# A change to a kernel

A Trainium2 kernel in Tile for eight cores. Each change is traced through the code before it is run; then its result is given, and at the end why.

## The inputs

From the reference program:

~~~python
D_MODEL = 1024
BATCH = 1
SEQ = 512
DEPTH = 1
CHUNK = 64
HEAD_DIM = 64
A_HEADS = 8
A_LEFT_CHUNKS = 8
A_BAND = (A_LEFT_CHUNKS + 1) * CHUNK
A_MAX_REL = 128
B_Q_HEADS = 8
B_KV_HEADS = 2
B_GROUP = B_Q_HEADS // B_KV_HEADS
B_WINDOW = 128
B_BAND_CHUNKS = B_WINDOW // CHUNK
B_BAND = B_BAND_CHUNKS * CHUNK
D_A = A_HEADS * HEAD_DIM
D_BQ = B_Q_HEADS * HEAD_DIM
D_BKV = B_KV_HEADS * HEAD_DIM
N_BRANCH = 2
D_IN = 3 * D_A + D_BQ + 2 * D_BKV + N_BRANCH * D_MODEL
D_FF = ((8 * D_MODEL // 3 + 255) // 256) * 256
ROPE_THETA = 10000.0
RMS_EPS = 1e-6
FFN_RES = 0.5
NEG_INF = -1e30
kernel_name = "hybrid_chunked_relbias_swa_sink_macaron"
_drawn_inputs = setup_float32
def setup_float32(seed: int = 0) -> dict:
    key = jax.random.key(0)
    ks = jax.random.split(key, 16)
    f32 = jnp.float32
    def w(k, shape, fan_in):
        return jax.random.normal(k, shape, f32) * (fan_in ** -0.5)
    def gain(k):
        return 1.0 + 0.02 * jax.random.normal(k, (DEPTH, D_MODEL), f32)
    return {
        "x": jax.random.normal(ks[0], (BATCH, SEQ, D_MODEL), f32),
        "g_ffn1": gain(ks[1]),
        "w_ffn1_gu": w(ks[2], (DEPTH, D_MODEL, 2 * D_FF), D_MODEL),
        "w_ffn1_down": w(ks[3], (DEPTH, D_FF, D_MODEL), D_FF),
        "g_mix": gain(ks[4]),
        "w_in": w(ks[5], (DEPTH, D_MODEL, D_IN), D_MODEL),
        "a_rel_bias": 0.5 * jax.random.normal(ks[6], (DEPTH, A_HEADS, 2 * A_MAX_REL + 1), f32),
        "b_sinks": jax.random.normal(ks[7], (DEPTH, B_Q_HEADS), f32),
        "w_branch_a": w(ks[8], (DEPTH, D_A, D_MODEL), D_A),
        "w_branch_b": w(ks[9], (DEPTH, D_BQ, D_MODEL), D_BQ),
        "w_out": w(ks[10], (DEPTH, D_MODEL, D_MODEL), D_MODEL),
        "g_ffn2": gain(ks[11]),
        "w_ffn2_gu": w(ks[12], (DEPTH, D_MODEL, 2 * D_FF), D_MODEL),
        "w_ffn2_down": w(ks[13], (DEPTH, D_FF, D_MODEL), D_FF),
        "g_final": 1.0 + 0.02 * jax.random.normal(ks[14], (D_MODEL,), f32),
    }
def setup_float32(seed=0):
    import zlib
    import numpy as np
    out = dict(_drawn_inputs(seed))
    spreads = {}
    factors = {'g_ffn1': 6.101, 'g_mix': 8.0, 'b_sinks': 8.0, 'g_ffn2': 7.181, 'g_final': 2.873}
    for name, (base, spread) in spreads.items():
        noise = np.random.default_rng([zlib.crc32(name.encode()), seed]).standard_normal(out[name].shape)
        drawn = base * np.exp(spread * noise) if base else spread * noise
        out[name] = __import__('jax').numpy.asarray(drawn.astype(out[name].dtype))
    for name, factor in factors.items():
        out[name] = (out[name] * factor).astype(out[name].dtype)
    return out
def setup_inputs():
    return {k: jnp.asarray(v).astype(jnp.bfloat16) for k, v in setup_float32(0).items()}
~~~

## The kernel

This version passes the check below.

~~~python
import numpy as np
import concourse.bass as bass
import concourse.tile as tile
from concourse import mybir
BF = mybir.dt.bfloat16
F16 = mybir.dt.float16
F32 = mybir.dt.float32
I32 = mybir.dt.int32
AF = mybir.ActivationFunctionType
AL = mybir.AluOpType
GROUPS = [list(range(8))]
CORES = ("core_a", "core_b", "hbm")
D, S, HB = 1024, 512, 256
FF, FC = 2816, 352
NEG = -1e30
RSQRT_MAGIC = 1597463007.0
PS_SCALE = 1.0 / 16.0
def input_shard_spec():
    return {
        "w_ffn1_down": (None, CORES, None),
        "w_ffn2_down": (None, CORES, None),
        "a_rel_bias": (None, CORES, None),
        "b_sinks": (None, CORES),
        "w_branch_a": (None, None, CORES),
        "w_branch_b": (None, None, CORES),
        "w_out": (None, CORES, None),
    }
TP, TC, TS, TE = 0, 64, 64 + 512, 64 + 1024
def _tables():
    t = np.zeros((128, TE + 32), np.float32)
    for i in range(32):
        t[64 + i + 32, TP + i] = -1.0
        t[64 + i, TP + i + 32] = 1.0
    inv = 10000.0 ** (-np.arange(32, dtype=np.float32) / 32)
    ang = np.arange(512, dtype=np.float32)[None, :] * inv[:, None].astype(np.float32)
    t[64:96, TC:TC + 512] = np.cos(ang)
    t[96:128, TC:TC + 512] = np.cos(ang)
    t[64:96, TS:TS + 512] = np.sin(ang)
    t[96:128, TS:TS + 512] = np.sin(ang)
    for p in range(128):
        t[p, TE + p % 32] = 1.0
    return t.astype(np.float16)
def kernel(tc, ins, outs):
    nc = tc.nc
    out = outs[0]
    x = ins["x"]
    tab_d = nc.inline_tensor(_tables(), name="const_tables")
    with (
        tc.sbuf_pool(name="cst", bufs=1) as cst,
        tc.sbuf_pool(name="big", bufs=1) as big,
        tc.sbuf_pool(name="wk", bufs=2) as wk,
        tc.psum_pool(name="ps", bufs=8) as ps,
        tc.tile_pool(name="dr", bufs=1, space=bass.MemoryType.DRAM) as dr,
    ):
        pid = nc.sync.partition_id()
        def bank(shape=(128, 512), dt=F32):
            return ps.tile(list(shape), dt, name="bk", tag="bk")
        P2 = range(2)
        a2a_src = [[[big.tile([128, 8, 4, 32], F16, name=f"as{s}{h}{p}") for p in P2] for h in P2] for s in range(3)]
        a2a_dst = [[[big.tile([128, 8, 128], F16, name=f"ad{s}{h}{p}") for p in (P2 if s + h < 3 else (0,))] for h in P2] for s in range(3)]
        ag_src = [[[cst.tile([128, 4, 32], F16, name=f"gs{s}{h}{p}") for p in P2] for h in P2] for s in range(2)]
        ag_dst = [[[big.tile([128, 8, 128], F16, name=f"gd{s}{h}{p}") for p in P2] for h in P2] for s in range(2)]
        r_src = [[cst.tile([128, 32], F32, name=f"rs{s}{h}") for h in P2] for s in range(2)]
        r_dst = [[big.tile([128, 8, 32], F32, name=f"rd{s}{h}") for h in P2] for s in range(2)]
        o_src = [cst.tile([128, 256], F16, name=f"os{h}") for h in P2]
        o_dst = [big.tile([128, 8, 256], F16, name=f"od{h}") for h in P2]
        y_src = [cst.tile([128, 256], BF, name=f"ys{h}") for h in P2]
        y_dst = [big.tile([128, 8, 256], BF, name=f"yd{h}") for h in P2]
        tail_dst = [big.tile([128, 8, 64], F16, name=f"adt{p}") for p in P2]
        shared = [t[:] for t in tail_dst] + [t[:] for g in (a2a_dst + ag_dst) for l in g for t in l] + [t[:] for g in (r_dst + [o_dst, y_dst]) for t in g]
        with tc.collective(replica_groups=GROUPS, shared_outs=shared, sems=32) as cc, tc.manual_schedule():
            sem_i = [0]
            def exch(dst, src, **kw):
                sem = cc.sems[sem_i[0]]
                sem_i[0] += 1
                inc = cc.remote_dma_broadcast_einops(dst, src, remote_sem=sem, **kw)
                cc.wait_inc(sem, inc, acquire=[dst])
            gl1 = cst.tile([8, 128], BF, name="gl1")
            gl = cst.tile([24, 128], BF, name="gl")
            sinkb = cst.tile([128, 1], BF, name="sinkb")
            x_sb = [big.tile([128, D], BF, name=f"x{t}") for t in range(4)]
            xr = x[0].rearrange("(t p) d -> p t d", p=128)
            for t in P2:
                nc.scalar.dma_start(out=x_sb[t][:, 0:512], in_=xr[:, t, 0:512])
            nc.scalar.dma_start(out=gl1[:], in_=ins["g_ffn1"][0].rearrange("(k p) -> k p", p=128))
            nc.scalar.preload_act_table(AF.Silu)
            def hold(dma, inst):
                tc.add_manual_dep(dma.ins, inst.ins.name, mybir.DependencyInfo(mybir.DependencyClass.Sync, mybir.DependencyReason.DATA), reason="pace")
            class GU:
                def __init__(self, w, tiles, rest):
                    self.v = w[0].rearrange("(k p) (e f) -> p k e f", p=128, e=2)
                    self.t, self.r = tiles, rest
                def load(self, c, after=None):
                    for e in P2:
                        d = nc.sync.dma_start(out=self.t[c][:, :, e, :], in_=self.v[:, 2 * c:2 * c + 2, e, bass.ds(pid * FC, 256)])
                        if after is not None:
                            hold(d, after)
                def load_rest(self, after=None):
                    for e in P2:
                        d = nc.sync.dma_start(out=self.r[:, :, e, :], in_=self.v[:, :, e, bass.ds(pid * FC + 256, FC - 256)])
                        if after is not None:
                            hold(d, after)
                def w(self, k, e, j, n):
                    if j == 2:
                        return self.r[:, k, e, :]
                    return self.t[k // 2][:, k % 2, e, j * 128:j * 128 + n]
            wdn_t = big.tile([128, 3, D], BF, name="wdn")
            def load_dn(w, after=None):
                wt = wdn_t
                for p in P2:
                    cs = slice(p * 512, p * 512 + 512)
                    for d in (
                        nc.sync.dma_start(out=wt[:, 0:2, cs], in_=w[0, 0:256, cs].rearrange("(k p) n -> p k n", p=128)),
                        nc.sync.dma_start(out=wt[0:96, 2, cs], in_=w[0, 256:352, cs]),
                    ):
                        if after is not None:
                            hold(d, after)
                return wt
            wgu_t = [big.tile([128, 2, 2, 256], BF, name=f"wgu{c}") for c in range(4)]
            wgr_t = big.tile([128, 8, 2, FC - 256], BF, name="wgr")
            w1 = GU(ins["w_ffn1_gu"], wgu_t, wgr_t)
            w2 = GU(ins["w_ffn2_gu"], wgu_t, wgr_t)
            w1.load(0)
            for t in P2:
                nc.sync.dma_start(out=x_sb[t][:, 512:1024], in_=xr[:, t, 512:1024])
            for c in (1, 2, 3):
                w1.load(c)
            w1.load_rest()
            for t in (2, 3):
                nc.sync.dma_start(out=x_sb[t][:], in_=xr[:, t, :])
            wd1 = load_dn(ins["w_ffn1_down"])
            xo = cst.tile([64, D], BF, name="xo")
            xv = x[0].rearrange("(h r i) d -> h r i d", h=2, r=8)
            for h in P2:
                nc.sync.dma_start(out=xo[h * 32:(h + 1) * 32, :], in_=xv[h, bass.ds(pid, 1), :, :])
            for i, nm in enumerate(("g_mix", "g_ffn2")):
                nc.sync.dma_start(out=gl[i * 8:(i + 1) * 8, :], in_=ins[nm][0].rearrange("(k p) -> k p", p=128))
            nc.sync.dma_start(out=gl[16:24, :], in_=ins["g_final"].rearrange("(k p) -> k p", p=128))
            nc.sync.dma_start(out=sinkb[:], in_=ins["b_sinks"][0:1, 0:1].to_broadcast([128, 1]))
            win = [big.tile([128, 8, 128], BF, name=f"win{i}") for i in range(5)]
            wv = ins["w_in"][0].rearrange("(k p) n -> p k n", p=128)
            kvh = pid // 4
            def load_win(i, after=None):
                pieces = {
                    0: ((0, 64, pid * 64), (64, 64, pid * 64 + 1536)),
                    1: ((0, 64, pid * 64 + 512), (64, 64, kvh * 64 + 2048)),
                    2: ((0, 64, pid * 64 + 1024), (64, 64, kvh * 64 + 2176)),
                    3: ((0, 128, pid * 128 + 2304),),
                    4: ((0, 128, pid * 128 + 3328),),
                }[i]
                for off, n, src in pieces:
                    d = nc.sync.dma_start(out=win[i][:, :, off:off + n], in_=wv[:, :, bass.ds(src, n)])
                    if after is not None:
                        hold(d, after)
            load_win(0)
            tab = cst.tile([128, TE + 32], F16, name="tab")
            nc.sync.dma_start(out=tab[:], in_=tab_d[:, :])
            perm = tab[64:128, TP:TP + 64]
            sel = tab[:, TE:TE + 32]
            cos, sin = tab[64:128, TC:TC + 512], tab[64:128, TS:TS + 512]
            rb = ins["a_rel_bias"]
            rext = dr.tile([1, 640], BF, name="rext")
            r0 = rb[0, 0:1, 256:257]
            rx = lambda a, ap: bass.AP(rext[:].tensor, rext[0:1, a:a + 1].offset, ap)
            nc.sync.dma_start(out=rext[:, 0:256], in_=rb[0, 0:1, 1:257])
            nc.sync.dma_start(out=rx(256, [[1, 384], [1, 1]]), in_=bass.AP(r0.tensor, r0.offset, [[0, 384], [1, 1]]))
            btr = cst.tile([128, 512], BF, name="btr")
            identb = cst.tile([128, 128], BF, name="identb")
            ident = cst.tile([128, 128], F16, name="ident")
            identf = cst.tile([128, 128], F32, name="identf")
            ones = cst.tile([128, 128], BF, name="ones")
            onesf = cst.tile([128, 128], F32, name="onesf")
            nc.gpsimd.memset(ones[:], 1.0)
            nc.gpsimd.affine_select(out=identb[:], in_=ones[:], compare_op=AL.is_equal, fill=0.0, base=0, pattern=[[-1, 128]], channel_multiplier=1)
            warm = cst.tile([128, 512], BF, name="warm")
            nc.vector.memset(warm[:], 0.0)
            nc.vector.memset(onesf[:], 1.0)
            nc.vector.tensor_copy(out=ident[:], in_=identb[:])
            nc.vector.tensor_copy(out=identf[:], in_=identb[:])
            maskb = cst.tile([128, 256], BF, name="maskb")
            nc.vector.memset(maskb[:], 0.0)
            nc.vector.memset(maskb[:, 0:64], NEG)
            nc.vector.memset(maskb[64:128, 64:128], NEG)
            nc.vector.memset(maskb[0:64, 192:256], NEG)
            def keep_warm(n):
                t = bank()
                for _ in range(n):
                    nc.tensor.matmul(t[:], warm[:, 0:128], warm[:], start=True, stop=True)
            keep_warm(6)
            gt1 = cst.tile([128, 8], F32, name="gt1")
            gt = cst.tile([128, 24], F32, name="gt")
            def gcol(i, p):
                return gt[:, (i - 1) * 8 + 4 * p:(i - 1) * 8 + 4 * p + 4].unsqueeze(2).to_broadcast([128, 4, 32])
            def rsqrt_steps(y_ap, ss_ap, shape):
                xm = wk.tile(shape, F32, name="xm")
                y = wk.tile(shape, F32, name="ry")
                a = wk.tile(shape, F32, name="ra")
                v = nc.vector
                al = 64.0 / 9.0
                return [
                    lambda: v.tensor_scalar(out=xm[:], in0=ss_ap, scalar1=al / D, scalar2=al * 1e-6, op0=AL.mult, op1=AL.add),
                    lambda: v.tensor_scalar(out=y[:].bitcast(I32), in0=xm[:].bitcast(I32), scalar1=-0.5, scalar2=RSQRT_MAGIC, op0=AL.mult, op1=AL.add),
                    lambda: v.tensor_tensor(out=a[:], in0=y[:], in1=y[:], op=AL.mult),
                    lambda: v.tensor_tensor(out=xm[:], in0=a[:], in1=xm[:], op=AL.mult),
                    lambda: v.scalar_tensor_tensor(out=a[:], in0=xm[:], scalar=-10.0 / 3.0, in1=xm[:], op0=AL.add, op1=AL.mult),
                    lambda: v.scalar_tensor_tensor(out=y_ap, in0=a[:], scalar=5.0, in1=y[:], op0=AL.add, op1=AL.mult),
                ]
            def run(*fs):
                r = None
                for f in fs:
                    r = f()
                return r
            xT = [big.tile([128, 8, HB], F16, name=f"xT{h}") for h in P2]
            Rx = [big.tile([128, HB], F32, name=f"Rx{h}") for h in P2]
            def x_transpose(h, c):
                nb = 4 if h == 0 and c == 0 else 2
                tps = [bank((128, 4 // nb, 256), BF) for _ in range(nb)]
                for j in range(4):
                    for t in P2:
                        k = 4 * c + j
                        nc.tensor.transpose(tps[j % nb][:, j // nb, t * 128:(t + 1) * 128], x_sb[2 * h + t][:, k * 128:(k + 1) * 128], identb[:])
                def ev(j):
                    k = 4 * c + j
                    src = tps[j % nb][:, j // nb, :]
                    if j % 2 == 0:
                        nc.vector.tensor_scalar(out=xT[h][:, k, :], in0=src, scalar1=gt1[:, k:k + 1], scalar2=None, op0=AL.mult)
                    else:
                        nc.scalar.activation(xT[h][:, k, :], src, AF.Copy, scale=gt1[:, k:k + 1])
                return [lambda j=j: ev(j) for j in range(4)]
            def x_squares(h, t, eng=None, c=None):
                if xss[h] is None:
                    xss[h] = wk.tile([128, 4], F32, name="ssx")
                junk = wk.tile([128, D], BF, name="junk", tag="sb")
                cs = slice(0, D) if c is None else slice(c * 512, c * 512 + 512)
                acc = xss[h][:, (0 if c is None else 2 * c) + t:(0 if c is None else 2 * c) + t + 1]
                xa = x_sb[2 * h + t][:, cs]
                if eng is not None:
                    nc.vector.tensor_tensor_reduce(out=junk[:, cs], in0=xa, in1=xa, scale=1.0, scalar=0.0, op0=AL.mult, op1=AL.add, accum_out=acc)
                else:
                    nc.scalar.activation(junk[:, cs], xa, AF.Square, accum_out=acc)
            xss = [None, None]
            def x_newton(h):
                rs = wk.tile([128, 2], F32, name="rsx")
                st = rsqrt_steps(rs[:], xss[h][:, 0:2], [128, 2])
                if h == 0:
                    st.insert(0, lambda: nc.vector.tensor_tensor(out=xss[h][:, 0:2], in0=xss[h][:, 0:2], in1=xss[h][:, 2:4], op=AL.add))
                return rs, st
            def x_diag(rs):
                hi = wk.tile([128, 2, 128], BF, name="dgh")
                lo = wk.tile([128, 2, 128], BF, name="dgl")
                for t in P2:
                    nc.vector.tensor_scalar(out=hi[:, t, :], in0=identb[:], scalar1=rs[:, t:t + 1], scalar2=None, op0=AL.mult)
                for t in P2:
                    nc.vector.scalar_tensor_tensor(out=lo[:, t, :], in0=identb[:], scalar=rs[:, t:t + 1], in1=hi[:, t, :], op0=AL.mult, op1=AL.subtract)
                return hi, lo
            def x_scale_bcast(h, dg):
                rp = bank()
                for i in P2:
                    nc.tensor.matmul(rp[:, 0:256], ones[:], dg[i][:].rearrange("p a b -> p (a b)"), start=i == 0, stop=i == 1)
                if h == 0:
                    nc.vector.tensor_copy(out=Rx[h][:], in_=rp[:, 0:256])
                else:
                    nc.scalar.copy(Rx[h][:], rp[:, 0:256])
            def ffn_mm(wgu, j, e, uT, ks, tile_=None):
                n = min(128, FC - j * 128)
                t = bank() if tile_ is None else tile_
                for k in ks:
                    nc.tensor.matmul(t[0:n, 0:HB], wgu.w(k, e, j, n), uT(k), start=k == 0, stop=k == 7)
                return t
            def act_tile():
                return [wk.tile([128, HB], F16, name=f"act{j}") for j in range(3)]
            def ffn_ev(g, u, j, R, act, sr_eng=None):
                n = min(128, FC - j * 128)
                gn = wk.tile([128, HB], F32, name="gn")
                sg = wk.tile([128, HB], F32, name="sg")
                sr = wk.tile([128, HB], F32, name="sr")
                def f_gn():
                    nc.vector.tensor_tensor(out=gn[0:n], in0=g[0:n, 0:HB], in1=R[0:n], op=AL.mult)
                    nc.scalar.activation(sg[0:n], gn[0:n], AF.Silu)
                def f_sr():
                    (sr_eng or nc.vector).tensor_tensor(out=sr[0:n], in0=sg[0:n], in1=R[0:n], op=AL.mult)
                def f_act():
                    return nc.vector.tensor_tensor(out=act[j][0:n], in0=u[0:n, 0:HB], in1=sr[0:n], op=AL.mult)
                return f_gn, f_sr, f_act
            def send_a2a(s, h, p):
                exch(a2a_dst[s][h][p][:], a2a_src[s][h][p][:].rearrange("p s k i -> p s (k i)"), rearrange="R p S f -> S p R f")
            def ffn_down(s, h, p, wdn, act, weave=(), hook=None, at=8, send=True):
                ts = [bank() for _ in range(4)]
                if p == 0:
                    order = [(kt, j) for kt in range(3) for j in range(4)]
                else:
                    order = [(kt, j) for j in range(4) for kt in range(3)]
                for i, (kt, j) in enumerate(order):
                    if i == at and hook is not None:
                        hook()
                    n = min(128, FC - kt * 128)
                    nc.tensor.matmul(ts[j][:, 0:HB], wdn[0:n, kt, (4 * p + j) * 128:(4 * p + j + 1) * 128], act[kt][0:n], start=kt == 0, stop=kt == 2)
                src = a2a_src[s][h][p]
                weave = list(weave)
                for j in range(4):
                    o, i = src[:, :, j, :], ts[j][:, 0:HB].rearrange("p (s i) -> p s i", s=8)
                    if j % 2:
                        for _ in range(3):
                            if weave:
                                weave.pop(0)()
                        last = nc.vector.tensor_scalar(out=o, in0=i, scalar1=PS_SCALE, scalar2=None, op0=AL.mult)
                    else:
                        nc.scalar.activation(o, i, AF.Copy, scale=PS_SCALE)
                run(*weave)
                if send:
                    send_a2a(s, h, p)
                return last
            hT = [[cst.tile([128, 4, 32], F32, name=f"hT{h}{p}") for p in P2] for h in P2]
            sqs = {}
            def tree(s, h, p, pe=False, eng=None):
                res = 0.5 if s == 1 else 0.5 / PS_SCALE
                r = a2a_dst[s][h][p]
                hf = hT[h][p][:].rearrange("p k i -> p (k i)")
                v = nc.vector
                if pe:
                    t3 = bank()
                    for k in range(8):
                        nc.tensor.matmul(t3[:, 0:128], ident[:], r[:, k, :], start=k == 0, stop=k == 7)
                    steps = []
                else:
                    t1 = wk.tile([128, 4, 128], F16, name="t1")
                    t2 = wk.tile([128, 2, 128], F16, name="t2")
                    t3 = wk.tile([128, 128], F32, name="t3")
                    te = eng or v
                    steps = [
                        lambda: te.tensor_tensor(out=t1[:], in0=r[:, 0:4, :], in1=r[:, 4:8, :], op=AL.add),
                        lambda: te.tensor_tensor(out=t2[:], in0=t1[:, 0:2, :], in1=t1[:, 2:4, :], op=AL.add),
                        lambda: te.tensor_tensor(out=t3[:], in0=t2[:, 0, :], in1=t2[:, 1, :], op=AL.add),
                    ]
                sq = wk.tile([128, 4, 32], BF, name=f"sq{p}")
                sqs[(s, h, p)] = sq
                def f_h():
                    i = v.scalar_tensor_tensor(out=hf, in0=t3[:, 0:128], scalar=res, in1=hf, op0=AL.mult, op1=AL.add)
                    nc.scalar.activation(sq[:].rearrange("p k i -> p (k i)"), hf, AF.Square)
                    return i
                def f_ag():
                    i = v.tensor_tensor(out=ag_src[s][h][p][:], in0=hT[h][p][:], in1=gcol(s + 1, p), op=AL.mult)
                    exch(ag_dst[s][h][p][:], ag_src[s][h][p][:].rearrange("p k i -> p (k i)"), repeat="R p f -> S p R f")
                    return i
                steps.append(f_h)
                if s < 2:
                    steps.append(f_ag)
                return steps
            def sums(s, h):
                ss = bank()
                for k in range(8):
                    nc.tensor.matmul(ss[:, 0:32], ones[:], sqs[(s, h, k // 4)][:, k % 4, :], start=k == 0, stop=k == 7)
                return ss
            def newton(s, h, ss):
                st = rsqrt_steps(r_src[s][h][:], ss[:, 0:32], [128, 32])
                def f_send():
                    i = st[-1]()
                    exch(r_dst[s][h][:], r_src[s][h][:], repeat="R p f -> S p R f")
                    return i
                return st[:-1] + [f_send]
            def R_of(s, h):
                return r_dst[s][h][:].rearrange("p r i -> p (r i)")
            def gathered(s, h):
                return lambda k: ag_dst[s][h][k // 4][:, :, (k % 4) * 32:(k % 4 + 1) * 32]
            QK = [big.tile([128, 2, HB], F16, name=f"QK{h}") for h in P2]
            QKB = [big.tile([128, 2, HB], F16, name=f"QKB{h}") for h in P2]
            V = [big.tile([128, 2, 128], F16, name=f"V{h}") for h in P2]
            gate = [[None, None], [None, None]]
            def w_mm(h, i, t=None, ks=range(8)):
                t = bank() if t is None else t
                u = gathered(0, h)
                for k in ks:
                    nc.tensor.matmul(t[:, 0:HB], win[i][:, k, :], u(k), start=k == 0, stop=k == 7)
                return t
            def qk_ev(h, q, k):
                return [
                    (lambda i=i, t=t: nc.vector.tensor_tensor(out=QK[h][:, i, :], in0=t[:, 0:HB], in1=R_of(0, h), op=AL.mult))
                    for i, t in ((0, q), (1, k))
                ]
            def rope_mul(h):
                hs = slice(h * HB, (h + 1) * HB)
                qc = wk.tile([128, 2, HB], F16, name="qc")
                qs = wk.tile([128, 2, HB], F16, name="qs")
                nc.vector.tensor_tensor(out=qc[64:128], in0=QK[h][64:128], in1=cos[:, hs].unsqueeze(1).to_broadcast([64, 2, HB]), op=AL.mult)
                nc.vector.tensor_tensor(out=qs[64:128], in0=QK[h][64:128], in1=sin[:, hs].unsqueeze(1).to_broadcast([64, 2, HB]), op=AL.mult)
                return qc, qs
            def rope_mm(h, qc, qs, mid):
                t = bank()
                nc.tensor.matmul(t[64:128, :], ident[64:128, 64:128], qc[64:128].rearrange("p a b -> p (a b)"), start=True, stop=False)
                mid()
                nc.tensor.matmul(t[64:128, :], perm, qs[64:128].rearrange("p a b -> p (a b)"), start=False, stop=True)
                nc.scalar.copy(QKB[h][64:128].rearrange("p a b -> p (a b)"), t[64:128, :])
            def v_ev(h, t):
                vts = wk.tile([128, HB], F16, name="vts")
                nc.vector.tensor_tensor(out=vts[:], in0=t[:, 0:HB], in1=R_of(0, h), op=AL.mult)
                return vts
            def v_tr(h, vts):
                vp = bank((128, 2, 128), F16)
                for j in P2:
                    nc.tensor.transpose(vp[:, j, :], vts[:, j * 128:(j + 1) * 128], ident[:])
                nc.scalar.copy(V[h][:], vp[:])
            def gate_ev(h, e, t):
                gn = wk.tile([128, HB], F32, name="gn")
                gt_t = cst.tile([128, HB], F16, name=f"gate{h}{e}")
                nc.vector.tensor_tensor(out=gn[:], in0=t[:, 0:HB], in1=R_of(0, h), op=AL.mult)
                nc.scalar.activation(gt_t[:], gn[:], AF.Tanh, scale=0.5)
                gate[h][e] = gt_t
            nsink = cst.tile([128, 1], F32, name="nsink")
            bt = cst.tile([128, 512], BF, name="bt")
            sbB = [cst.tile([128, 257], F32, name=f"sbB{t}") for t in range(4)]
            def attn_consts():
                nc.vector.tensor_scalar(out=nsink[:], in0=sinkb[:], scalar1=-1.0, scalar2=None, op0=AL.mult)
                for t in range(4):
                    n = 128 if t == 0 else 256
                    nc.vector.tensor_copy(out=sbB[t][:, n:n + 1], in_=nsink[:])
                bl = btr[:, 511:512]
                nc.vector.tensor_scalar(out=bt[:], in0=bass.AP(bl.tensor, bl.offset, [list(bl.ap[0]), [-1, 512]]), scalar1=8.0, scalar2=None, op0=AL.mult)
                nc.vector.memset(bt[0:64, 448:512], NEG)
            class Unit:
                def __init__(self, t, br):
                    self.t, self.br, self.h = t, br, t // 2
                    self.k0 = 0 if br == 0 else max(0, t - 1)
                    self.nk = t + 1 - self.k0
                    self.n = self.nk * 128
                def s(self):
                    src = QK if self.br == 0 else QKB
                    pr = slice(self.br * 64, self.br * 64 + 64)
                    self.sp = bank()
                    qs = slice((self.t % 2) * 128, (self.t % 2) * 128 + 128)
                    kt = self.k0
                    while kt <= self.t:
                        hh = kt // 2
                        ke = min(self.t + 1, 2 * hh + 2)
                        nc.tensor.matmul(self.sp[:, (kt - self.k0) * 128:(ke - self.k0) * 128], src[self.h][pr, 0, qs], src[hh][pr, 1, (kt % 2) * 128:(kt % 2) * 128 + (ke - kt) * 128], start=True, stop=True)
                        kt = ke
                def mx(self):
                    n = self.n
                    self.nm = wk.tile([128, 1], F32, name=f"nm{self.br}")
                    if self.br == 0:
                        self.sb = wk.tile([128, 512], F32, name="sb", tag="sb")
                        b_ap = bt[:, 512 - n:512]
                    else:
                        self.sb = sbB[self.t]
                        b_ap = maskb[:, 256 - n:256]
                    nc.vector.tensor_tensor_reduce(out=self.sb[:, 0:n], in0=self.sp[:, 0:n], in1=b_ap, scale=-0.125, scalar=(3e38 if self.br == 0 else nsink[:]), op0=AL.add, op1=AL.min, accum_out=self.nm[:])
                def ex(self):
                    n = self.n + self.br
                    self.p = wk.tile([128, 513], F16, name=f"p{self.br}")
                    self.sm = wk.tile([128, 1], F32, name=f"sm{self.br}")
                    return nc.scalar.activation(self.p[:, 0:n], self.sb[:, 0:n], AF.Exp, bias=self.nm[:], scale=-1.0, accum_out=self.sm[:])
                def nr(self, pre=None, mid=None):
                    if pre is not None:
                        pre()
                    rc = wk.tile([128, 1], F32, name=f"rc{self.br}")
                    self.pn = wk.tile([128, 512], F16, name=f"pn{self.br}")
                    nc.vector.reciprocal(out=rc[:], in_=self.sm[:])
                    if mid is not None:
                        mid()
                    nc.vector.tensor_scalar(out=self.pn[:, 0:self.n], in0=self.p[:, 0:self.n], scalar1=rc[:], scalar2=None, op0=AL.mult)
                def tr(self, eng):
                    pt = bank((128, 4, 128), F16)
                    for j in range(self.nk):
                        nc.tensor.transpose(pt[:, j, :], self.pn[:, j * 128:(j + 1) * 128], ident[:])
                    self.pts = wk.tile([128, 4, 128], F16, name=f"pts{self.br}")
                    if eng is nc.scalar:
                        eng.copy(self.pts[:, 0:self.nk, :], pt[:, 0:self.nk, :])
                    else:
                        eng.tensor_copy(out=self.pts[:, 0:self.nk, :], in_=pt[:, 0:self.nk, :])
                def pv(self, o, j):
                    pr = slice(self.br * 64, self.br * 64 + 64)
                    tl = self.t % 2
                    kt = self.k0 + j
                    nc.tensor.matmul(o[pr, tl * 128:(tl + 1) * 128], V[kt // 2][:, kt % 2, self.br * 64:self.br * 64 + 64], self.pts[:, j, :], start=j == 0, stop=j == self.nk - 1)
            def pv_all(h):
                o = bank()
                la = [(A[t], j) for t in (2 * h, 2 * h + 1) for j in range(A[t].nk)]
                lb = [(B[t], j) for t in (2 * h, 2 * h + 1) for j in range(B[t].nk)]
                d = max(0, len(la) - len(lb))
                for un, j in la[:d]:
                    un.pv(o, j)
                la = la[d:]
                for i in range(max(len(la), len(lb))):
                    for l in (la, lb):
                        if i < len(l):
                            l[i][0].pv(o, l[i][1])
                return o
            def attn_out(h, o):
                i = nc.scalar.copy(o_src[h][:], o[:, 0:HB])
                exch(o_dst[h][:], o_src[h][:], repeat="R p f -> S p R f")
                return i
            def branch_mm(h, mid=None):
                g = o_dst[h]
                ya, yb = bank(), bank()
                for r in range(8):
                    if r == 4 and mid is not None:
                        mid()
                    nc.tensor.matmul(ya[:, 0:HB], wbr[0:64, r, :], g[0:64, r, :], start=r == 0, stop=r == 7)
                    nc.tensor.matmul(yb[:, 0:HB], wbr[64:128, r, :], g[64:128, r, :], start=r == 0, stop=r == 7)
                ma = wk.tile([128, HB], F16, name="ma")
                mb = wk.tile([128, HB], F16, name="mb")
                mg = wk.tile([128, HB], F16, name="mg")
                return mg, [
                    lambda: nc.vector.scalar_tensor_tensor(out=ma[:], in0=gate[h][0][:], scalar=1.0, in1=ya[:, 0:HB], op0=AL.add, op1=AL.mult),
                    lambda: nc.vector.scalar_tensor_tensor(out=mb[:], in0=gate[h][1][:], scalar=1.0, in1=yb[:, 0:HB], op0=AL.add, op1=AL.mult),
                    lambda: nc.vector.tensor_tensor(out=mg[:], in0=ma[:], in1=mb[:], op=AL.add),
                ]
            def w_out(h, mg):
                tiles = []
                for q in range(4):
                    t = bank((128, 2, HB))
                    for j in P2:
                        nc.tensor.matmul(t[:, j, :], wo[:, (2 * q + j) * 128:(2 * q + j + 1) * 128], mg[:], start=True, stop=True)
                    tiles.append(t)
                done = []
                def ev():
                    p = len(done)
                    src = a2a_src[1][h][p]
                    for q in P2:
                        o = src[:, :, 2 * q:2 * q + 2, :].rearrange("p s j i -> p j s i")
                        i = tiles[2 * p + q][:].rearrange("p j (s i) -> p j s i", s=8)
                        if q:
                            last = nc.vector.tensor_copy(out=o, in_=i)
                        else:
                            nc.scalar.copy(o, i)
                    send_a2a(1, h, p)
                    done.append(last)
                    return last
                return ev
            def final_hg(h, p):
                hg = wk.tile([128, 4, 32], F16, name=f"hgf{p}")
                nc.vector.tensor_tensor(out=hg[:], in0=hT[h][p][:], in1=gcol(3, p), op=AL.mult)
                return hg
            def final_t(tp, p, hg):
                for kk in range(4):
                    k = 4 * p + kk
                    q = k // 2
                    nc.tensor.transpose(tp[32 * q:32 * q + 32, (k % 2) * 128:(k % 2) * 128 + 128], hg[:, kk, :], ident[:], tile_position=(0, 32 * q))
            def final_ss(ss):
                junk = wk.tile([128, 32], F32, name="junk2")
                ssc = wk.tile([128, 1], F32, name="ssc")
                nc.vector.tensor_tensor_reduce(out=junk[:], in0=ss[:, 0:32], in1=sel, scale=1.0, scalar=0.0, op0=AL.mult, op1=AL.add, accum_out=ssc[:])
                return ssc
            def final_o(h, tp, rs):
                nc.vector.tensor_scalar(out=y_src[h][:], in0=tp[:], scalar1=rs[:], scalar2=None, op0=AL.mult)
            def final_send(h):
                n = 128 if h == 0 else 32
                for p in range(128 // n):
                    pr = slice(n * p, n * p + n)
                    exch(y_dst[h][pr], y_src[h][pr], repeat="R p f -> S p R f")
            def store(h, after=None):
                for q in range(4):
                    d = (nc.scalar if h and q % 2 else nc.sync).dma_start(out=out[0, h * HB:(h + 1) * HB, q * 256:(q + 1) * 256].rearrange("(r p) d -> p r d", p=32), in_=y_dst[h][32 * q:32 * q + 32])
                    if after is not None:
                        hold(d, after)
            xh = [(lambda k: xT[0][:, k, :]), (lambda k: xT[1][:, k, :])]
            gt_ps = bank((128, 8), BF)
            nc.tensor.transpose(gt_ps[:], gl1[:], identb[0:8, 0:8])
            nc.vector.tensor_copy(out=gt1[:], in_=gt_ps[:])
            x_squares(0, 0, None, 0)
            x_squares(0, 1, None, 0)
            for ev in x_transpose(0, 0):
                ev()
            gu_ = [[bank(), bank()], [bank(), bank()]]
            def f1_step(c, js=P2):
                for j in js:
                    for e in P2:
                        ffn_mm(w1, j, e, xh[0], (2 * c, 2 * c + 1), gu_[j][e])
            f1_step(0)
            x_squares(0, 0, None, 1)
            x_squares(0, 1, nc.vector, 1)
            rs0, st = x_newton(0)
            evs = x_transpose(0, 1)
            run(*st[0:2], evs[0], evs[1], evs[2], evs[3], *st[2:])
            f1_step(1)
            dg = x_diag(rs0)
            f1_step(2)
            f1_step(3, (0,))
            ffn_mm(w1, 1, 0, xh[0], (6, 7), gu_[1][0])
            x_scale_bcast(0, dg)
            ffn_mm(w1, 1, 1, xh[0], (6, 7), gu_[1][1])
            act = act_tile()
            g = ffn_mm(w1, 2, 0, xh[0], range(8))
            u = ffn_mm(w1, 2, 1, xh[0], range(8))
            gn0, sr0, ac0 = ffn_ev(gu_[0][0], gu_[0][1], 0, Rx[0], act)
            gn1, sr1, ac1 = ffn_ev(gu_[1][0], gu_[1][1], 1, Rx[0], act, nc.gpsimd)
            gn2, sr2, ac2 = ffn_ev(g, u, 2, Rx[0], act)
            run(gn0, gn1, sr0, sr1, gn2, ac0, sr2, ac1, ac2)
            x_squares(1, 0)
            x_squares(1, 1)
            for ev in x_transpose(1, 0) + x_transpose(1, 1):
                ev()
            rs1, st = x_newton(1)
            l0 = ffn_down(0, 0, 0, wd1, act, st)
            dg1 = x_diag(rs1)
            load_win(1, l0)
            nc.sync.dma_start(out=btr[:], in_=rx(0, [[1, 128], [1, 512]]))
            gt_ps = bank((128, 24), BF)
            nc.tensor.transpose(gt_ps[:], gl[:], identb[0:24, 0:24])
            xop = bank((128, 8, 64), BF)
            for k in range(8):
                nc.tensor.transpose(xop[:, k, :], xo[:, k * 128:(k + 1) * 128], identb[0:64, 0:64])
            nc.vector.tensor_copy(out=gt[:], in_=gt_ps[:])
            l1 = ffn_down(0, 0, 1, wd1, act)
            x_scale_bcast(1, dg1)
            for h in P2:
                for p in P2:
                    nc.vector.tensor_copy(out=hT[h][p][:], in_=xop[:, 4 * p:4 * p + 4, h * 32:(h + 1) * 32])
            load_win(2, l1)
            def gu(wgu, j, uT, R, act, mid=None, eng=None):
                g = ffn_mm(wgu, j, 0, uT, range(8))
                r = mid() if mid is not None else None
                u = ffn_mm(wgu, j, 1, uT, range(8))
                return ffn_ev(g, u, j, R, act, eng) + ((r,) if mid is not None else ())
            act = act_tile()
            gn, sr, ac = gu(w1, 0, xh[1], Rx[1], act, None, nc.gpsimd)
            t = tree(0, 0, 0)
            run(t[0], gn, t[1], t[2], sr, t[3], t[4], ac)
            attn_consts()
            identq = cst.tile([128, 128], F32, name="identq")
            epsf = cst.tile([128, 1], F32, name="epsf")
            nhalf = cst.tile([128, 1], F32, name="nhalf")
            nc.gpsimd.memset(nhalf[:], -0.5)
            nc.gpsimd.memset(epsf[:], 4e-6 * PS_SCALE * PS_SCALE)
            nc.gpsimd.tensor_scalar(out=identq[:], in0=identf[:], scalar1=2.0 * PS_SCALE, scalar2=None, op0=AL.mult)
            gn, sr, ac = gu(w1, 1, xh[1], Rx[1], act, None, nc.gpsimd)
            t = tree(0, 0, 1)
            run(t[0], gn, t[1], t[2], sr, t[3])
            hold_a = t[4]()
            ac1 = ac
            gn, sr, ac = gu(w1, 2, xh[1], Rx[1], act)
            q = w_mm(0, 0, None, range(4))
            n = newton(0, 0, sums(0, 0))
            gn()
            ac1()
            nc.scalar.preload_act_table(AF.Exp)
            run(*n[0:3], sr, n[3], ac, n[4])
            n[5]()
            load_win(3, hold_a)
            k = w_mm(0, 1, None, range(4))
            load_win(4, ffn_down(0, 1, 0, wd1, act))
            w_mm(0, 0, q, range(4, 8))
            w_mm(0, 1, k, range(4, 8))
            run(*qk_ev(0, q, k))
            qc, qs = rope_mul(0)
            i = ffn_down(0, 1, 1, wd1, act)
            wbr = big.tile([128, 8, 128], BF, name="wbr")
            wo = big.tile([128, D], BF, name="wo")
            hold(nc.sync.dma_start(out=wbr[0:64, :, :], in_=ins["w_branch_a"][0].rearrange("(r k) n -> k r n", k=64)), i)
            nc.sync.dma_start(out=wbr[64:128, :, :], in_=ins["w_branch_b"][0].rearrange("(r k) n -> k r n", k=64))
            A = [Unit(t, 0) for t in range(4)]
            B = [Unit(t, 1) for t in range(4)]
            rope_mm(0, qc, qs, lambda: run(A[0].s, A[1].s))
            A[0].mx()
            A[0].ex()
            A[1].mx()
            A[1].ex()
            run(*tree(0, 1, 0, True))
            A[0].nr()
            B[0].s()
            B[1].s()
            B[0].mx()
            B[0].ex()
            B[1].mx()
            B[1].ex()
            A[1].nr()
            v = w_mm(0, 2)
            vts = v_ev(0, v)
            i = run(*tree(0, 1, 1, True))
            w2.load(0, i)
            A[0].tr(nc.scalar)
            A[1].tr(nc.scalar)
            v_tr(0, vts)
            B[0].nr()
            B[1].nr()
            ga = w_mm(0, 3, None, range(4))
            nt = newton(0, 1, sums(0, 1))
            run(nt[0])
            B[0].tr(nc.vector)
            B[1].tr(nc.scalar)
            w_mm(0, 3, ga, range(4, 8))
            run(*nt[1:])
            o = pv_all(0)
            i = attn_out(0, o)
            hold(nc.sync.dma_start(out=wo[:], in_=ins["w_out"][0]), i)
            w2.load(1)
            w2.load(2)
            w2.load_rest()
            gate_ev(0, 0, ga)
            q1 = w_mm(1, 0)
            k1 = w_mm(1, 1)
            gb = w_mm(0, 4)
            run(*qk_ev(1, q1, k1))
            gate_ev(0, 1, gb)
            qc, qs = rope_mul(1)
            mg, ops = branch_mm(0)
            rope_mm(1, qc, qs, lambda: run(A[2].s, A[3].s))
            run(*ops)
            A[2].mx()
            v1 = w_mm(1, 2, None, range(4))
            w0 = w_out(0, mg)
            w0()
            A[2].ex()
            w2.load(3, w0())
            A[3].mx()
            A[3].ex()
            B[2].s()
            B[3].s()
            w_mm(1, 2, v1, range(4, 8))
            B[2].mx()
            B[2].ex()
            B[3].mx()
            B[3].ex()
            A[2].nr()
            A[3].nr()
            t0 = tree(1, 0, 0, False, nc.gpsimd)
            run(*t0[0:3])
            ga = w_mm(1, 3)
            gb = w_mm(1, 4, None, range(4))
            t1 = tree(1, 0, 1, True)
            vts = v_ev(1, v1)
            t1[0]()
            B[2].nr(None, t1[1])
            B[3].nr()
            A[2].tr(nc.scalar)
            A[3].tr(nc.scalar)
            v_tr(1, vts)
            w_mm(1, 4, gb, range(4, 8))
            B[2].tr(nc.vector)
            B[3].tr(nc.scalar)
            run(*t0[3:5])
            o = pv_all(1)
            attn_out(1, o)
            act = act_tile()
            uT, R = gathered(1, 0), R_of(1, 0)
            gu0 = [bank(), bank()]
            for k in (4, 5, 6, 7):
                nc.tensor.matmul(gu0[0][:, 0:HB], w2.w(k, 0, 0, 128), uT(k), start=k == 4, stop=False)
            nt = newton(1, 0, sums(1, 0))
            i = run(*nt)
            for k in (4, 5, 6, 7):
                nc.tensor.matmul(gu0[1][:, 0:HB], w2.w(k, 1, 0, 128), uT(k), start=k == 4, stop=False)
            wd2 = load_dn(ins["w_ffn2_down"], i)
            nc.scalar.preload_act_table(AF.Silu)
            gate_ev(1, 0, ga)
            gate_ev(1, 1, gb)
            for e in P2:
                for k in range(4):
                    nc.tensor.matmul(gu0[e][:, 0:HB], w2.w(k, e, 0, 128), uT(k), start=False, stop=k == 3)
            gn, sr, ac = ffn_ev(gu0[0], gu0[1], 0, R, act)
            gn()
            mg, ops = branch_mm(1)
            run(sr, *ops, ac)
            g1 = ffn_mm(w2, 1, 0, uT, range(8))
            w1o = w_out(1, mg)
            gn, sr, ac = ffn_ev(g1, ffn_mm(w2, 1, 1, uT, range(8)), 1, R, act)
            gn()
            w1o()
            w1o()
            run(sr, ac)
            gn, sr, ac = gu(w2, 2, uT, R, act, None, nc.gpsimd)
            t0 = tree(1, 1, 0)
            run(gn, sr, *t0[0:4], ac, t0[4])
            ffn_down(2, 0, 0, wd2, act, (), lambda: run(*tree(1, 1, 1, True)), 8, False)
            ffn_down(2, 0, 1, wd2, act, (), lambda: run(*newton(1, 1, sums(1, 1)), lambda: send_a2a(2, 0, 0)), 3)
            act = act_tile()
            uT, R = gathered(1, 1), R_of(1, 1)
            gn0, sr0, ac0 = gu(w2, 0, uT, R, act, None, nc.gpsimd)
            t0, t1 = tree(2, 0, 0), tree(2, 0, 1)
            run(gn0, sr0, t0[0], t0[1], t1[0])
            gn1, sr1, ac1 = gu(w2, 1, uT, R, act, None, nc.gpsimd)
            run(gn1, sr1, t0[2], t1[1], t0[3], t1[2], t1[3])
            hg0 = final_hg(0, 0)
            ac0()
            hg1 = final_hg(0, 1)
            tp = bank((128, 256), F16)
            def fin0():
                ss = sums(2, 0)
                final_t(tp, 0, hg0)
                return ss
            gn2, sr2, ac2, ss = gu(w2, 2, uT, R, act, fin0)
            final_t(tp, 1, hg1)
            run(gn2, ac1)
            ssc = final_ss(ss)
            ms0 = wk.tile([128, 1], F32, name="ms0")
            rs = wk.tile([128, 1], F32, name="rsf0")
            nc.vector.tensor_scalar(out=ms0[:], in0=ssc[:], scalar1=1.0 / D, scalar2=1e-6, op0=AL.mult, op1=AL.add)
            nc.gpsimd.tensor_tensor(out=rs[:], in0=ms0[:], in1=nhalf[:], op=AL.pow)
            run(sr2, ac2)
            final_o(0, tp, rs)
            final_send(0)
            ffn_down(2, 1, 0, wd2, act)
            src = a2a_src[2][1][1]
            for j in range(4):
                t = bank()
                for kt in range(3):
                    n = min(128, FC - kt * 128)
                    nc.tensor.matmul(t[:, 0:HB], wd2[0:n, kt, (4 + j) * 128:(5 + j) * 128], act[kt][0:n], start=kt == 0, stop=kt == 2)
                i = t[:, 0:HB].rearrange("p (s i) -> p s i", s=8)
                if j % 2:
                    last = nc.scalar.activation(src[:, :, j, :], i, AF.Copy, scale=PS_SCALE)
                else:
                    nc.vector.tensor_scalar(out=src[:, :, j, :], in0=i, scalar1=PS_SCALE, scalar2=None, op0=AL.mult)
                if j % 2:
                    exch(tail_dst[j // 2][:], src[:, :, j - 1:j + 1, :].rearrange("p s k i -> p s (k i)"), rearrange="R p S f -> S p R f")
            nc.scalar.preload_act_table(AF.Sqrt)
            fin = [bank() for _ in range(3)]
            spans = [(0, 4), (4, 2), (6, 2)]
            recv = [a2a_dst[2][1][0], tail_dst[0], tail_dst[1]]
            sqp = [wk.tile([128, n, 32], BF, name=f"sqf{g}") for g, (_, n) in enumerate(spans)]
            hgp = [wk.tile([128, n, 32], F16, name=f"hgt{g}") for g, (_, n) in enumerate(spans)]
            tp = bank((128, 256), F16)
            ssf = bank()
            def fin_res(g):
                k0, n = spans[g]
                nc.tensor.matmul(fin[g][:, 0:32 * n], identq[:], hT[1][k0 // 4][:, k0 % 4:k0 % 4 + n, :].rearrange("p k i -> p (k i)"), start=True, stop=False)
            def fin_sum(g):
                n = spans[g][1]
                for k in range(8):
                    nc.tensor.matmul(fin[g][:, 0:32 * n], ident[:], recv[g][:, k, :], start=False, stop=k == 7)
            def fin_sq(g):
                k0, n = spans[g]
                nc.scalar.activation(sqp[g][:].rearrange("p k i -> p (k i)"), fin[g][:, 0:32 * n], AF.Square)
                gc = gt[:, 16 + k0:16 + k0 + n].unsqueeze(2).to_broadcast([128, n, 32])
                nc.vector.tensor_tensor(out=hgp[g][:], in0=fin[g][:, 0:32 * n].rearrange("p (k i) -> p k i", k=n), in1=gc, op=AL.mult)
            def fin_ss(g):
                k0, n = spans[g]
                for k in range(n):
                    for q in range(4):
                        nc.tensor.matmul(ssf[32 * q:32 * q + 32, 0:1], sqp[g][:, k, :], ones[:, 0:1], start=k0 + k == 0, stop=k0 + k == 7, tile_position=(0, 32 * q))
            def fin_t(g):
                k0, n = spans[g]
                for kk in range(n):
                    k = k0 + kk
                    q = k // 2
                    nc.tensor.transpose(tp[32 * q:32 * q + 32, (k % 2) * 128:(k % 2) * 128 + 128], hgp[g][:, kk, :], ident[:], tile_position=(0, 32 * q))
            for g in range(3):
                fin_res(g)
            keep_warm(1)
            fin_sum(0)
            store(0, last)
            fin_sq(0)
            fin_sum(1)
            fin_sq(1)
            fin_sum(2)
            fin_ss(0)
            fin_ss(1)
            fin_t(0)
            fin_sq(2)
            fin_t(1)
            fin_ss(2)
            fin_t(2)
            sd = wk.tile([128, 1], F32, name="sd")
            rs = wk.tile([128, 1], F32, name="rsf")
            nc.scalar.activation(sd[:], ssf[:, 0:1], AF.Sqrt, scale=1.0 / D, bias=epsf[:])
            nc.vector.reciprocal(out=rs[:], in_=sd[:])
            final_o(1, tp, rs)
            final_send(1)
            store(1)
~~~

## The check

Each version is built for the chip and then run in the instruction-level simulator with its race detector on. The run must end, and the outputs must be finite and agree with the reference within bounds. A version can fail by a data race, a semaphore race, a deadlock, NaN or inf, wrong values, a read of memory that it has not written, or a refusal by the build. The simulator fills memory that was never written with NaN and refuses most reads of bytes that still belong to an earlier tile. Tile gives a tile its slot at its first write; tiles of one tag take their slots in the order in which the code first writes them, while other ready work may be reordered; a deadlock over slots is found when the kernel is built.

## Change 1, to the kernel above

~~~diff
--- before.py
+++ after.py
@@ -748,15 +748,16 @@
                     nc.tensor.matmul(gu0[e][:, 0:HB], w2.w(k, e, 0, 128), uT(k), start=False, stop=k == 3)
             gn, sr, ac = ffn_ev(gu0[0], gu0[1], 0, R, act)
             gn()
+            g1 = ffn_mm(w2, 1, 0, uT, range(8))
             mg, ops = branch_mm(1)
-            run(sr, *ops, ac)
-            g1 = ffn_mm(w2, 1, 0, uT, range(8))
+            u1 = ffn_mm(w2, 1, 1, uT, range(8))
+            gn1, sr1, ac1 = ffn_ev(g1, u1, 1, R, act)
+            run(gn1, sr, *ops)
             w1o = w_out(1, mg)
-            gn, sr, ac = ffn_ev(g1, ffn_mm(w2, 1, 1, uT, range(8)), 1, R, act)
-            gn()
+            ac()
             w1o()
             w1o()
-            run(sr, ac)
+            run(sr1, ac1)
             gn, sr, ac = gu(w2, 2, uT, R, act, None, nc.gpsimd)
             t0 = tree(1, 1, 0)
             run(gn, sr, *t0[0:4], ac, t0[4])
~~~

### Trace

1. The diff, in order.
 - `g1 = ffn_mm(w2, 1, 0, uT, range(8))` moves ahead of `branch_mm(1)`: one `bk` bank, reading `wgu_t` and `ag_dst[1][0]`.
 - The second half of j=1 becomes `u1`, issued after `branch_mm(1)` and before `w_out`: one more `bk` bank.
 - `ffn_ev` now returns `gn1, sr1, ac1`, and `gn1` runs before the j=0 `sr`. This touches tags `gn`, `sg` and `sr`, two slots each.
 - j=0 `ac()` moves behind `w_out(1, mg)`; `run(sr1, ac1)` ends the section.

2. Do the names still bind properly? `sr` and `ac` keep the j=0 closures until `gn, sr, ac = gu(w2, 2, ...)` rebinds them, which follows both uses. `gn1, sr1, ac1` are called before the later `gn1, sr1, ac1 = gu(w2, 1, ...)`. Inside `ffn_ev`, `j`, `gn`, `sg`, `sr` and `act` are arguments or locals of each call. Act[0] is written by `ac`, act[1] by `ac1` and act[2] by the later `ac`, each once and all before `ffn_down(2, 0, 0, ...)`.

3. Tag `gn`, two slots. First writes run gate_ev(1,0), gate_ev(1,1), j=0, j=1. The j=0 tile needs the first Tanh finished and j=1 the second; both Tanh activations precede on ScalarE and wait on nothing from this section. For `sg`, j=0 and j=1 take the two slots, both live until `sr` and `sr1`. The next `sg` is written by the j=2 `gn`, after `sr` has read the j=0 tile. For `sr`, j=0 is live until `ac`, j=1 until `ac1`, and the j=2 write (on GpSimd) comes after `ac`. Two live tiles at most, so two slots suffice.

4. PSUM, eight banks. Could `w_out` starve because gu0[1] is now held past it?
 - Before the section, `ga` and `gb` are freed by the two `gate_ev` calls, and the `sums(1, 0)` bank by the first Newton step.
 - gu0[0] is freed by j=0 `gn()`. Then g1, ya, yb and u1 are written: with gu0[1], five banks, or six while gu0[0] is still being read.
 - `gn1` frees g1; `ops[0]` and `ops[1]` free ya and yb. All of these are traced before `w_out`.
 - `w_out` adds four: gu0[1], u1 and four makes six of eight.

5. Does that count hold if slots rotate strictly, rather than being taken from whichever are free? Counting from gu0[0]=0: ss=1, gu0[1]=2, g1=3, ya=4, yb=5, u1=6, w_out=7..10. Number 10 would then want gu0[1]'s bank, freed by a later `ac`. The passing kernel settles this: `ga`, `gb`, the `t3` bank of `t1`, A[2] and A[3] `pt`, `vp`, B[2] and B[3] `pt`, then `o`. That makes `o` the ninth tile from `ga`, with `ga` still unread until `gate_ev(1, 0, ga)`, behind Newton steps that need a later matmul. Strict rotation would lock there, so banks come from the free ones. Even under rotation, `ac` waits for nothing from `w_out`.

6. Is there a wait cycle across engines? TensorE order: g1, branch, u1, w_out. VectorE order: gn multiply, gn1 multiply, sr, ma, mb, mg, ac, then the w_out copies. `gn1` needs g1, which is earlier on TensorE. `ma` needs the branch sums. `w_out` needs `mg`, which needs no later matmul. `ac` needs only gu0[1] and `sr`. ScalarE runs Silu for j=0, Silu for j=1, then `nc.scalar.copy` in `ev`. No engine waits on work queued behind its own wait.

7. Data for the moved g1: `w2.w(k, 1-column block)` reads `wgu_t`, loaded by `w2.load(0..3)`, well before. All eight k are reached; `uT(k)` covers `ag_dst[1][0][0]` and `[1]`, both acquired by `wait_inc` in `exch`, and gu0 already read the same. `R` was read by j=0 `gn`.

8. Accumulation and bank conflicts. The PSUM page of the Trainium skill warns that a `first_mm` clears the written bits of a whole bank in the quadrants it touches. g1, u1, ya and yb are separate `bank()` tiles, so g1's and u1's `start=k == 0` cannot disturb ya or yb, and no reader shares a bank with a writer. gu0[1] was closed by `stop=k == 3` before `ac`.

9. Semaphores: `sem_i` advances inside `exch` only. The moved lines hold no `exch`; both `w1o()` calls keep their place between `attn_out(1, o)` and tree(1,1,0), so every core numbers them alike.

10. Operands: `ac` and `ac1` are VectorE with one PSUM input each; `sr` and `sr1` use VectorE on SBUF. No new shape arises.

11. Weighing: no fault was met. The riskiest access is `w_out`'s fourth bank while gu0[1] and u1 are held; `run(gn1, sr, *ops)` closes it by freeing g1, ya and yb first. The forecast is that the version passes.

Verdict before the run: it passes the check (chance of passing: 93 in 100).

### Result

The version passed the check.

## Why change 1 passed

A near version read memory that it had not written, or went out of bounds:

~~~text
concourse.bass_interp.WorkerFailure: Worker process crashed during simulation: 3 (exit code 1), 6 (exit code 1), 8 (exit code 1)
Worker 3 raised RuntimeError: Attempt to read data for sbuf tensor mg_1229 (id: 263) accessed memory that's uninitialized
(The other workers' errors are in this exception's `raised`, and on stderr.)
~~~

From that version to this one:

~~~diff
--- before.py
+++ after.py
@@ -752,7 +752,8 @@
             mg, ops = branch_mm(1)
             u1 = ffn_mm(w2, 1, 1, uT, range(8))
+            gn1, sr1, ac1 = ffn_ev(g1, u1, 1, R, act)
+            run(gn1, sr, *ops)
             w1o = w_out(1, mg)
-            gn1, sr1, ac1 = ffn_ev(g1, u1, 1, R, act)
-            run(gn1, sr, *ops, ac)
+            ac()
             w1o()
             w1o()
~~~

The easiest break is the order between the branch merge and the output projection. `w_out` issues its matmuls when it is called, and they read `mg[:]`. The only writer of that tile is the third closure in `ops`, the add of `ma` and `mb`. Here `run(gn1, sr, *ops)` precedes `w1o = w_out(1, mg)`, so `mg` is written first and the matmuls depend on that write.

The near version called `w_out(1, mg)` first and ran `*ops` afterwards, in `run(gn1, sr, *ops, ac)`. Tile takes dependencies from accesses in traced order, so the matmuls had no earlier write to wait for. The message matches: a read of `mg_1229` that is uninitialized, in SBUF.

Moving only `ac()` behind `w_out` is safe. It reads `gu0[1]` and the j=0 `sr` tile and writes act[0], and none of these is touched by `w_out`. With `gu0[1]` and u1 held, the four tiles of `w_out` bring the count to six of eight banks, because g1, ya and yb have their last reads in `gn1` and the first two `ops`.

On a chip. No chip run of this version is shown, and a pass in the simulator leaves that open.

The trace in hindsight. The forecast was right. Step 6 only touched on the deciding point: "`w_out` needs `mg`, which needs no later matmul"; it did not state that `run(gn1, sr, *ops)` is traced before `w_out(1, mg)`, whose matmuls read `mg`, and step 11 ranked the banks as the riskiest access instead of the first read of `mg`. Step 5 calls `o` the ninth tile from `ga`, and a recount agrees: from `ga` the list is `ga`, `gb`, `t3`, `vp`, four `pt` and `o`, which is nine, so that count stands; Step 4's six of eight also recounts. The run settles the doubt over slots: the build found no deadlock.

To carry over. When deferred closures are regrouped around a call that issues instructions at once, check that the closure writing each operand runs before that call; here `*ops` must run before `w_out(1, mg)`.
